# A change to a kernel

A Trainium2 kernel in Tile. Each change is traced through the code before it is run; then its result is given, and at the end why.

## The inputs

From the reference program:

~~~python
D_MODEL = 1024
BATCH = 1
SEQ = 256
DEPTH = 2
HEAD_DIM = 64
A_HEADS = 6
A_KV_HEADS = 2
B_HEADS = 6
C_HEADS = 4
C_KV_HEADS = 2
MIX_WIDTH = HEAD_DIM * (A_HEADS + B_HEADS + C_HEADS)
PROJ_WIDTHS = (A_HEADS * HEAD_DIM, A_KV_HEADS * HEAD_DIM, A_KV_HEADS * HEAD_DIM,
               B_HEADS * HEAD_DIM, B_HEADS * HEAD_DIM, B_HEADS * HEAD_DIM,
               C_HEADS * HEAD_DIM, C_KV_HEADS * HEAD_DIM, C_KV_HEADS * HEAD_DIM)
PROJ_WIDTH = sum(PROJ_WIDTHS)
ROPE_THETA = 10000.0
GRID_W = 64
Q_BLOCK = 128
DILATED_PATTERNS = ((128, 1), (512, 4), (2048, 16))
LOCAL_HALF_WINDOW = 128
LOCAL_BLOCK = 128
PEER_HEADS = 8
N_KEYS = 128
N_EXPERTS = N_KEYS * N_KEYS
PEER_TOPK = 16
PEER_DK = 128
PEER_CHUNK = 128
NORM_EPS = 1e-6
NEG_INF = -1e30
ATTN_SCALE = HEAD_DIM ** -0.5
kernel_name = "hybrid_parallel_heads_peer_encoder"
_drawn_inputs = setup_inputs
def setup_inputs(seed: int = 0) -> dict:
    key = jax.random.key(seed)
    ks = jax.random.split(key, 12)
    f32 = jnp.float32
    nrm = lambda k, shape: jax.random.normal(k, shape, dtype=f32)
    return {
        "x": nrm(ks[0], (BATCH, SEQ, D_MODEL)),
        "attn_norm": 1.0 + 0.02 * nrm(ks[1], (DEPTH, D_MODEL)),
        "w_in": nrm(ks[2], (DEPTH, D_MODEL, PROJ_WIDTH)) * D_MODEL ** -0.5,
        "qk_gain": 1.0 + 0.02 * nrm(ks[3], (DEPTH, 3, 2, HEAD_DIM)),
        "sink_logits": 0.5 * nrm(ks[4], (DEPTH, C_HEADS)),
        "out_norm": 1.0 + 0.02 * nrm(ks[5], (DEPTH, MIX_WIDTH)),
        "w_out": nrm(ks[6], (DEPTH, MIX_WIDTH, D_MODEL)) * MIX_WIDTH ** -0.5,
        "ffn_norm": 1.0 + 0.02 * nrm(ks[7], (DEPTH, D_MODEL)),
        "peer_wq": nrm(ks[8], (DEPTH, D_MODEL, PEER_HEADS * PEER_DK)) * D_MODEL ** -0.5,
        "peer_keys": nrm(ks[9], (DEPTH, PEER_HEADS, 2, N_KEYS, PEER_DK // 2)) * (PEER_DK // 2) ** -0.5,
        "peer_u": nrm(ks[10], (DEPTH, N_EXPERTS, D_MODEL)) * D_MODEL ** -0.5,
        "peer_v": nrm(ks[11], (DEPTH, N_EXPERTS, D_MODEL)) * PEER_HEADS ** -0.5,
    }
def setup_inputs(seed=0):
    import zlib
    import numpy as np
    out = dict(_drawn_inputs(seed))
    spreads = {}
    factors = {'sink_logits': 8.0}
    for name, (base, spread) in spreads.items():
        noise = np.random.default_rng([zlib.crc32(name.encode()), seed]).standard_normal(out[name].shape)
        drawn = base * np.exp(spread * noise) if base else spread * noise
        out[name] = __import__('jax').numpy.asarray(drawn.astype(out[name].dtype))
    for name, factor in factors.items():
        out[name] = (out[name] * factor).astype(out[name].dtype)
    return out
~~~

## The kernel

This version passes the check below. Parts that the changes do not touch are left out, as marked.

~~~python
import math
from contextlib import ExitStack
import concourse.bass as bass
import concourse.tile as tile
from concourse import mybir
from concourse._compat import with_exitstack
F32 = mybir.dt.float32
I32 = mybir.dt.int32
BF = mybir.dt.bfloat16
U32 = mybir.dt.uint32
AF = mybir.ActivationFunctionType
OP = mybir.AluOpType
AX = mybir.AxisListType
# ... lines 14 to 19 stand in the diff
NK = 640
C_ID = 0
C_IO = 128
C_BB = 144
# ... lines 24 to 33 stand in the diff
    wp = ctx.enter_context(tc.tile_pool(name="wp", bufs=N8))
    t4 = ctx.enter_context(tc.tile_pool(name="t4", bufs=N4))
    sp = ctx.enter_context(tc.tile_pool(name="sp", bufs=2))
    pp = ctx.enter_context(tc.tile_pool(name="pp", bufs=4, space=PSUM))
    pa = ctx.enter_context(tc.tile_pool(name="pa", bufs=1, space=PSUM))
    def big(name):
        return t4.tile([128, 1024], F32, tag="t4", name=name)
    def slab(name):
        return wp.tile([128, 2048], F32, tag="w8", name=name)
    def bank(tag, name):
        return pa.tile([128, 512], F32, tag=tag, name=name)
    def ps(name):
        return pp.tile([128, 512], F32, tag="ps", name=name)
    X = cp.tile([128, 2, 1024], F32, name="X")
    CON = cp.tile([128, C_END - C_BB], F32, name="CON")
    CI = cp.tile([128, C_BB], F32, name="CI")
    ident = CI[:, C_ID:C_ID + 128]
    iota = CI[:, C_IO:C_IO + 16]
    biasB = CON[:, 0:512].rearrange("p (b k) -> p b k", b=2)
    biasC = CON[:, 512:1024].rearrange("p (b k) -> p b k", b=2)
# ... lines 54 to 60 stand in the diff
    FG = cp.tile([128, 1024], F32, name="FG")
    GA = cp.tile([128, 24], F32, name="GA")
    SK = cp.tile([128, 4], F32, name="SK")
# ... lines 64 to 73 stand in the diff
            return WKV[l][2].rearrange("p (k c) -> p k c", k=8)[:, k, :]
        i = (0 if c0 == 0 else 3) + k // 4
        return WKV[l][i].rearrange("p (k c) -> p k c", k=4)[:, k % 4, :]
    def w_qi(l, k, c):
        return WQI[l][2 * c + k // 4].rearrange("p (k c) -> p k c", k=4)[:, k % 4, :]
    def w_o(l, m, z):
        return WO[l][m // 2].rearrange("p (m c) -> p m c", m=2)[:, m % 2, z * 512:(z + 1) * 512]
    def w_q(l, k, h):
        return WQ[l][h // 2].rearrange("p (k c) -> p k c", k=8)[:, k, (h % 2) * 128:(h % 2) * 128 + 128]
    QG = {}
    def load_small(l):
        if l:
            nc.sync.dma_start(GA, gains[l])
        g = QG[l] = big(f"qkg{l}")
        nc.sync.dma_start(g[:, :768], qkg[l].partition_broadcast(128))
    def load_late(l):
        nc.sync.dma_start(KEYS, keys[l])
        nc.sync.dma_start(SK, sinks[l].partition_broadcast(128))
        nc.sync.dma_start(FG, ffn_gain[l].partition_broadcast(128))
    def rope_tables(l):
        gv = QG[l][:, :768].rearrange("p (w s d) -> p w s d", w=2, s=6)
        for b in range(2):
# ... lines 96 to 122 stand in the diff
        sq = big(f"{name}_sq")
        ss = sp.tile([128, 2], F32, tag="ss", name=f"{name}_ss")
# ... lines 125 to 138 stand in the diff
    RH = {}
    def norm_h(l, b):
# ... lines 141 to 147 stand in the diff
        RH[l, b] = rms_of(X[:, b, :], f"h{l}{b}", f"rh{b}")
    def qk_rope(raw, h0, nh, groups, b, name):
        cs = slice(h0 * 64, (h0 + nh) * 64)
        rawv = raw[:, cs].rearrange("p (h d) -> p h d", d=64)
        t1 = big(f"{name}_t1")
        t2 = big(f"{name}_t2")
        a1 = t1[:, :nh * 64].rearrange("p (h d) -> p h d", d=64)
        a2 = t2[:, :nh * 64].rearrange("p (h d) -> p h d", d=64)
# ... lines 156 to 171 stand in the diff
            for c in range(q):
# ... lines 173 to 191 stand in the diff
            if c0 == 0:
                nc.scalar.activation(raw[:, :512], p, AF.Copy, scale=r)
                yield
                yield from qk_rope(raw, 0, 8, ((0, 2, 1), (2, 6, 3)), b, f"kr{l}{b}")
            elif c0 == 512:
                nc.scalar.activation(raw[:, 512:640], p[:, :128], AF.Copy, scale=r)
                nc.scalar.activation(V[:, b, :128], p[:, 128:256], AF.Copy, scale=r)
                yield
                yield from qk_rope(raw, 8, 2, ((0, 2, 5),), b, f"ks{l}{b}")
            else:
                nc.scalar.activation(V[:, b, 128:], p, AF.Copy, scale=r)
            yield
# ... lines 204 to 210 stand in the diff
    def proj_q(l, b):
        raw = QRAW[l, b] = big(f"qraw{l}{b}")
# ... lines 213 to 219 stand in the diff
                yield
    def rope_q(l, b):
# ... lines 222 to 227 stand in the diff
        yield
    def pair_info(p):
        if p < 3:
            return 0, [(p + 3 * s, s) for s in range(2)]
        if p < 6:
            return 1, [(2 * (p - 3) + s, 2 + 2 * (p - 3) + s) for s in range(2)]
        return 2, [(p - 6 + 2 * s, 8 + s) for s in range(2)]
    KTILE = [0, 0, 0, 1, 2, 3, 4, 4]
    H2, H2T = {}, {}
    GROUPS = ((0, 3), (3, 6), (6, 8))
    RF = {}
    def attn(l, b, filler=None):
        idle = filler is not None
        mix = [(bank(f"acc{z}", f"mix{l}{b}{z}") if idle else ps(f"mix{l}{b}{z}")).rearrange("p (m q) -> p m q", m=4)
               for z in range(2)]
        mT = big(f"mT{l}{b}").rearrange("p (m q) -> p m q", m=8)
        sq = big(f"msq{l}{b}").rearrange("p (m q) -> p m q", m=8)
        SC, PR, PTT, SM = {}, {}, {}, {}
        def scores(g):
            SC[g] = [ps(f"sc{l}{b}{g}{s}") for s in range(2)]
# ... lines 248 to 254 stand in the diff
            m = sp.tile([128, 4], F32, tag="am", name=f"m{l}{b}{g}")
            nm = sp.tile([128, 4], F32, tag="anm", name=f"nm{l}{b}{g}")
            ls = sp.tile([128, 4], F32, tag="als", name=f"l{l}{b}{g}")
            src = {}
            for i in range(2):
                kind, _ = pair_info(2 * g + i)
                for s in range(2):
# ... lines 262 to 294 stand in the diff
            PT = big(f"PT{l}{b}{g}").rearrange("p (t j q) -> p t j q", t=2, j=4)
# ... lines 296 to 302 stand in the diff
            hds = []
            for i in range(2):
                kind, hd = pair_info(2 * g + i)
                hds += [(h % 2, 3 * kind + h // 2, vh, 2 * i + s) for s, (h, vh) in enumerate(hd)]
            lo = [a for a in hds if a[0] == 0]
            hi = [a for a in hds if a[0] == 1]
# ... lines 309 to 315 stand in the diff
        def leave(g):
            m0, m1 = GROUPS[g]
            for a, e in ((m0, min(m1, 4)), (max(m0, 4), m1)):
# ... lines 319 to 325 stand in the diff
        def project(g):
            m0, m1 = GROUPS[g]
            if idle and g == 0:
                pw = pa.tile([128, 1024], F32, tag="hm", name=f"wo{l}{b}{g}")
                pz = [pw[:, 0:512], pw[:, 512:1024]]
            else:
                pz = [ps(f"wo{l}{b}{g}{z}") for z in range(2)]
# ... lines 333 to 354 stand in the diff
                steps(filler, n)
        scores(0)
        yield
        softmax(0)
        yield
        scores(1)
        yield
        softmax(1)
        yield
        divide(0)
        wait(4)
        yield
        if idle:
            keys_t(l, 1, 4, 5)
        values(0)
        scores(2)
        yield
        divide(1)
        softmax(2)
        yield
        pv(0)
        values(1)
        scores(3)
        yield
        divide(2)
# ... lines 380 to 386 stand in the diff
        divide(3)
        yield
        yield from project(0)
        pv(2)
        values(3)
        yield
        leave(1)
        yield
        p1 = project(1)
        next(p1)
        yield
        pv(3)
        yield
        leave(2)
        yield
        yield from p1
        yield from project(2)
# ... lines 404 to 410 stand in the diff
        yield
        RF[l, b] = rms_of(X[:, b, :], f"f{l}{b}", f"rf{b}")
        yield
    def mixer_in(l, b):
# ... lines 415 to 421 stand in the diff
        BEST[l, b] = sp.tile([128, 8, 16], F32, tag="best", name=f"best{l}{b}")
        EF[l, b] = sp.tile([128, 128], F32, tag="ef", name=f"ef{l}{b}", bufs=1)
# ... lines 424 to 442 stand in the diff
        pq = ps(f"rq{nm}")
# ... lines 444 to 450 stand in the diff
        nc.scalar.activation(q2[:, :n * 128], pq[:, :n * 128], AF.Copy)
        yield
        sS = sp.tile([128, 2, 256], F32, tag="sS", name=f"sS{nm}", bufs=1)
# ... lines 454 to 460 stand in the diff
        yield
        val = sp.tile([128, 2, 2, 16], F32, tag="rval", name=f"rv{nm}")[:, :, :n]
        idx = sp.tile([128, 2, 2, 16], U32, tag="ridx", name=f"ri{nm}")[:, :, :n]
        scr = sp.tile([128, 2, 128], F32, tag="rscr", name=f"rscr{nm}", bufs=1)
        pos = sp.tile([128, 2, 16], U32, tag="rpos", name=f"rpos{nm}")[:, :n]
        FX = {}
        for hh in range(n):
            yield from top16(*[(val[:, p, hh, :], idx[:, p, hh, :], sS[:, p, hh * 128:(hh + 1) * 128], scr[:, p, :])
                               for p in range(2)])
            FX[hh] = sp.tile([128, 2, 16, 16], BF, tag="fx", name=f"fx{nm}{hh}")
            for p in range(2):
# ... lines 472 to 481 stand in the diff
            yield from top16((BEST[l, b][:, h0 + hh, :], pos[:, hh, :], c, scr[:, 0, :112]))
        ia = sp.tile([128, 2, 16], I32, tag="ia", name=f"ia{nm}")[:, :n]
# ... lines 484 to 513 stand in the diff
        yield
# ... lines 515 to 526 stand in the diff
    ROW, ACC = {}, {}
    def fetch(l, b, s):
# ... lines 529 to 534 stand in the diff
    def weigh(l, b, s):
        a = ACT[l, b]
        nc.scalar.activation(a[:, s:s + 2], DOT[l, b][:, s:s + 2], AF.Gelu)
        gate = GATE[l, b].rearrange("p h k -> p (h k)")
        for i in range(s, s + 2):
            nc.scalar.activation(a[:, i:i + 1], a[:, i:i + 1], AF.Copy, scale=gate[:, i:i + 1])
        for i in range(s, s + 2):
            d = DG[l, b, i] = sp.tile([128, 128], F32, tag="dg", name=f"dg{l}{b}{i}", bufs=6)
            nc.scalar.activation(d, ident, AF.Copy, scale=a[:, i:i + 1])
    def gather_up(l, b, s):
        for i in range(s, s + 2):
            for h in range(2):
                nc.tensor.matmul(ACC[l, b][h], DG[l, b, i], ROW[l, b, i][:, 1024 + h * 512:1536 + h * 512],
                                 start=(i == 0), stop=(i == 127), skip_group_check=True)
# ... lines 549 to 555 stand in the diff
        DOT[l, b] = sp.tile([128, 128], F32, tag="dot", name=f"dot{l}{b}")
        ACT[l, b] = sp.tile([128, 128], F32, tag="act", name=f"act{l}{b}")
        mixer_in(l, b)
    uv_rows = (uv0, uv1)
    def run(*gens):
        gens = list(gens)
        while gens:
            for g in list(gens):
                if next(g, 0) == 0:
                    gens.remove(g)
    def chain(*gens):
        for g in gens:
            for _ in g:
                yield 1
    def once(f, *a):
        f(*a)
        yield 1
    def steps(gen, n):
        for _ in range(n):
            if next(gen, 0) == 0:
                return
    def rest(gen):
        for _ in gen:
            pass
    HEADS = ((0, 1), (1, 1), (2, 2), (4, 2), (6, 2))
# ... lines 581 to 587 stand in the diff
    load_small(0)
    load(wkv, WKV, 0, "wkv", (3, 4))
# ... lines 590 to 620 stand in the diff
                steps(rq, 1)
# ... lines 622 to 644 stand in the diff
                    rq = chain(*[route(l, 1, *h) for h in HEADS])
                if b == 1 and s == 16 and l + 1 < L:
                    load_small(l + 1)
                    load(wkv, WKV, l + 1, "wkv", range(5))
# ... lines 649 to 656 stand in the diff
                open_block(l, 1)
        rest(bg)
        settle(l, 1)
def _constants():
    import numpy as np
    p = np.arange(128)
    con = np.zeros((128, C_END), np.float32)
    con[:, C_ID:C_ID + 128] = np.eye(128, dtype=np.float32)
    con[:, C_IO:C_IO + 16] = np.arange(16)
    k = np.arange(256)
    bB = np.zeros((128, 2, 256), np.float32)
    bC = np.zeros((128, 2, 256), np.float32)
    tab = np.zeros((128, 2, 4, 64), np.float32)
    e = np.arange(64)
    f64 = (10000.0 ** (-np.arange(0, 64, 2) / 64.0)).astype(np.float32)
    f32 = (10000.0 ** (-np.arange(0, 32, 2) / 32.0)).astype(np.float32)
    for b in range(2):
        q = (p + 128 * b)[:, None]
        d = np.abs(q - k[None, :])
        cnt = np.zeros((128, 256))
        for w, r in ((128, 1), (512, 4), (2048, 16)):
            half = w // (2 * r)
            cnt += (d % r == 0) & (d // r <= half)
        bB[:, b] = np.where(cnt > 0, np.log(np.maximum(cnt, 1)), -1e30)
        bC[:, b] = np.where(d <= 128, 0.0, -1e30)
        pos = (p + 128 * b).astype(np.float32)[:, None]
        row, col = np.floor(pos / 64), pos % 64
        angA = np.where(e[None, :] < 32, row, col).astype(np.float32) * f32[e % 16][None, :]
        ang1 = pos * f64[e % 32][None, :]
        sgA = np.where(e % 32 < 16, -1.0, 1.0)
        sg1 = np.where(e < 32, -1.0, 1.0)
        tab[:, b, 0] = np.cos(angA.astype(np.float64))
        tab[:, b, 1] = np.sin(angA.astype(np.float64)) * sgA
        tab[:, b, 2] = np.cos(ang1.astype(np.float64))
        tab[:, b, 3] = np.sin(ang1.astype(np.float64)) * sg1
    con[:, C_BB:C_BB + 512] = bB.reshape(128, 512)
    con[:, C_BC:C_BC + 512] = bC.reshape(128, 512)
    con[:, C_TAB:C_TAB + 512] = tab.reshape(128, 512)
    return con
def kernel(x, attn_norm, w_in, qk_gain, sink_logits, out_norm, w_out, ffn_norm, peer_wq, peer_keys,
           peer_u, peer_v):
    import numpy as np
    import concourse.bacc as _bacc
    from concourse.bass_utils import run_bass_kernel_spmd as _run
    A = [np.asarray(t) for t in (x, attn_norm, w_in, qk_gain, sink_logits, out_norm, w_out, ffn_norm,
                                 peer_wq, peer_keys, peer_u, peer_v)]
    x, attn_norm, w_in, qk_gain, sink_logits, out_norm, w_out, ffn_norm, peer_wq, peer_keys, peer_u, peer_v = A
    L = w_in.shape[0]
    b = np.cumsum([0, 384, 128, 128, 384, 384, 384, 256, 128, 128])
    qa, ka, va, qb, kb, vb, qc, kc, vc = [w_in[:, :, b[i]:b[i + 1]] for i in range(9)]
    def heads(t, order):
        s = t.reshape(L, 1024, -1, 64)[:, :, order]
# ... lines 709 to 712 left out
    wkv = np.concatenate([ka, kb, kc, va, vb, vc], axis=2)
    wkv = np.concatenate([slabs(wkv[:, :, :512], 512, 4), slabs(wkv[:, :, 512:768], 256, 8),
                          slabs(wkv[:, :, 768:], 512, 4)], axis=1)
    wqi = slabs(np.concatenate([heads(qa, [0, 3, 1, 4, 2, 5]), qb, heads(qc, [0, 2, 1, 3])], axis=2), 512, 4)
    uv = [np.concatenate([peer_u[l], peer_v[l]], axis=1) for l in range(2)]
    keys = peer_keys.transpose(0, 2, 4, 1, 3).reshape(L, 128, 8, 128)
    gains = np.concatenate([attn_norm.reshape(L, 8, 128).transpose(0, 2, 1),
                            out_norm.reshape(L, 8, 128).transpose(0, 2, 1),
                            ffn_norm.reshape(L, 8, 128).transpose(0, 2, 1)], axis=2)
# ... lines 722 to 724 left out
    gs = np.concatenate([g[:, 0:2][:, :, swA], g[:, 2:][:, :, sw1]], axis=1)
    qkg = np.concatenate([g, gs], axis=1).reshape(L, 768)
    arrays = {
        "x": x.reshape(256, 1024), "wkv": wkv, "wqi": wqi, "w_out": slabs(w_out, 1024, 2),
# ... lines 729 to 732 left out
    feeds, args = {}, []
    for name, a in arrays.items():
        a = np.ascontiguousarray(a)
        feeds[f"in_{name}_dram"] = a
        args.append(nc.dram_tensor(f"in_{name}_dram", a.shape, mybir.dt.from_np(a.dtype), kind="ExternalInput").ap())
    args.append(nc.dram_tensor("out_0_dram", (256, 1024), F32, kind="ExternalOutput").ap())
    with tile.TileContext(nc) as tc:
        tile_trunk(tc, *args)
    r = _run(nc, [feeds], core_ids=[0])
    return r.results[0]["out_0_dram"].reshape(1, 256, 1024)
~~~

## The check

Each version is built for the chip and then run in the instruction-level simulator with its race detector on. The run must end, and the outputs must be finite and agree with the reference within bounds. A version can fail by a data race, a semaphore race, a deadlock, NaN or inf, wrong values, a read of memory that it has not written, or a refusal by the build. The simulator fills memory that was never written with NaN and refuses most reads of bytes that still belong to an earlier tile. Tile gives a tile its slot at its first write; tiles of one tag take their slots in the order in which the code first writes them, while other ready work may be reordered; a deadlock over slots is found when the kernel is built.

## Change 1, to the kernel above

~~~diff
--- before.py
+++ after.py
@@ -14,6 +14,8 @@
 PSUM = bass.MemoryType.PSUM
 NEG = -3.0e38
 N8 = 15
+DVE_SHARE = 1.15
+PE_SHARE = 0.72
 N4 = 9
 EPS = 1e-6
 NKV = 1280
@@ -24,10 +26,26 @@
 C_BC = 656
 C_TAB = 1168
 C_END = 1680
+class Meter:
+    def __init__(self, engine, base, column):
+        self.engine, self.base, self.column, self.spent = engine, base, column, 0.0
+    def __getattr__(self, name):
+        f = getattr(self.engine, name)
+        def issue(*args, **kw):
+            n = 0
+            for a in (*args, *kw.values()):
+                shape = getattr(a, "shape", None)
+                if shape is not None:
+                    n = max(n, math.prod(shape[1:]))
+            self.spent += self.base + self.column * n
+            return f(*args, **kw)
+        return issue
 @with_exitstack
 def tile_trunk(ctx: ExitStack, tc: tile.TileContext, x, wkv, wq_in, w_out, wq, keys, uv0, uv1,
                cons, qkg, sinks, gains, ffn_gain, out):
     nc = tc.nc
+    dve = Meter(nc.vector, 0.09, 1 / 960)
+    pe = Meter(nc.tensor, 0.0, 4 / 2400)
     L = wkv.shape[0]
     ctx.enter_context(tc.manual_schedule())
     cp = ctx.enter_context(tc.tile_pool(name="cp", bufs=1))
@@ -54,7 +72,7 @@
     tab = CON[:, 1024:1536].rearrange("p (b t d) -> p b t d", b=2, t=4)
     iox = cp.tile([128, 16, 16], BF, name="iox")
     ones = cp.tile([128, 1], F32, name="ones")
-    nc.vector.memset(ones, 1.0)
+    dve.memset(ones, 1.0)
     KT = cp.tile([128, 5, 256], F32, name="KT")
     V = cp.tile([128, 2, NK], F32, name="V")
     KEYS = cp.tile([128, 8, 128], F32, name="KEYS")
@@ -64,10 +82,12 @@
     RT = cp.tile([128, 2, 2, 6, 64], F32, name="RT")
     QT = cp.tile([128, 8, 128], F32, name="QT")
     WKV, WQI, WO, WQ = {}, {}, {}, {}
-    def load(src, dst, l, name, tiles):
+    def load(src, dst, l, name, tiles, parts=1):
         for i in tiles:
             t = slab(f"{name}{l}_{i}")
-            nc.sync.dma_start(t, src[l, i])
+            for z in range(parts):
+                cs = slice(z * (2048 // parts), (z + 1) * (2048 // parts))
+                nc.sync.dma_start(t[:, cs], src[l, i, :, cs])
             dst.setdefault(l, []).append(t)
     def w_kv(l, k, c0, n):
         if n == 256:
@@ -96,27 +116,27 @@
             for m in range(3):
                 for w in range(2):
                     t = 2 * (m > 0) + w
-                    nc.vector.tensor_tensor(
+                    dve.tensor_tensor(
                         out=RT[:, b, w, 2 * m:2 * m + 2, :], in0=gv[:, w, 2 * m:2 * m + 2, :],
                         in1=tab[:, b, t:t + 1, :].to_broadcast([128, 2, 64]), op=OP.mult)
-                    nc.vector.tensor_scalar(RT[:, b, w, 2 * m, :], RT[:, b, w, 2 * m, :],
+                    dve.tensor_scalar(RT[:, b, w, 2 * m, :], RT[:, b, w, 2 * m, :],
                                             0.125, None, OP.mult)
     def rsqrt(a, n, name, tag="rs_r"):
         t = sp.tile([128, n], I32, tag="rs_i", name=f"{name}_i")
         w = sp.tile([128, n], F32, tag="rs_w", name=f"{name}_w")
         h = sp.tile([128, n], F32, tag="rs_h", name=f"{name}_h")
         r = sp.tile([128, n], F32, tag=tag, name=f"{name}_r")
-        nc.vector.tensor_scalar(t, a.bitcast(I32), 1, None, OP.logical_shift_right)
-        nc.vector.tensor_scalar(h, a, -0.5, None, OP.mult)
-        nc.vector.tensor_scalar(t, t, -1.0, float(0x5F3759DF), OP.mult, OP.add)
+        dve.tensor_scalar(t, a.bitcast(I32), 1, None, OP.logical_shift_right)
+        dve.tensor_scalar(h, a, -0.5, None, OP.mult)
+        dve.tensor_scalar(t, t, -1.0, float(0x5F3759DF), OP.mult, OP.add)
         src = t.bitcast(F32)
         for _ in range(3):
             if n == 1:
-                nc.vector.scalar_tensor_tensor(out=w, in0=src, scalar=h[:, 0:1], in1=src, op0=OP.mult, op1=OP.mult)
+                dve.scalar_tensor_tensor(out=w, in0=src, scalar=h[:, 0:1], in1=src, op0=OP.mult, op1=OP.mult)
             else:
-                nc.vector.tensor_tensor(out=w, in0=src, in1=src, op=OP.mult)
-                nc.vector.tensor_tensor(out=w, in0=w, in1=h, op=OP.mult)
-            nc.vector.scalar_tensor_tensor(out=r, in0=w, scalar=1.5, in1=src, op0=OP.add, op1=OP.mult)
+                dve.tensor_tensor(out=w, in0=src, in1=src, op=OP.mult)
+                dve.tensor_tensor(out=w, in0=w, in1=h, op=OP.mult)
+            dve.scalar_tensor_tensor(out=r, in0=w, scalar=1.5, in1=src, op0=OP.add, op1=OP.mult)
             src = r
         return r
     def rms_of(src, name, tag="rs_r"):
@@ -125,14 +145,14 @@
         for z in range(2):
             nc.scalar.activation(sq[:, z * 512:(z + 1) * 512], src[:, z * 512:(z + 1) * 512], AF.Square,
                                  scale=1.0 / 32, accum_out=ss[:, z:z + 1])
-        nc.vector.tensor_scalar(ss[:, 0:1], ss[:, 0:1], ss[:, 1:2], EPS, OP.add, OP.add)
+        dve.tensor_scalar(ss[:, 0:1], ss[:, 0:1], ss[:, 1:2], EPS, OP.add, OP.add)
         return rsqrt(ss[:, 0:1], 1, name, tag)
     def transposes(src, n, dst_evac, name):
         for j0 in range(0, n, 4):
             m = min(4, n - j0)
             p = ps(f"{name}_{j0}")
             for j in range(m):
-                nc.tensor.transpose(p[:, j * 128:(j + 1) * 128],
+                pe.transpose(p[:, j * 128:(j + 1) * 128],
                                     src[:, (j0 + j) * 128:(j0 + j + 1) * 128], ident)
             dst_evac(j0, m, p[:, :m * 128].rearrange("p (j t) -> p j t", t=128))
     HT = {}
@@ -141,7 +161,7 @@
         h = big(f"hT{l}{b}")
         HT[l, b] = h.rearrange("p (k t) -> p k t", k=8)
         def ev(j0, m, p):
-            nc.vector.tensor_tensor(out=HT[l, b][:, j0:j0 + m, :], in0=p,
+            dve.tensor_tensor(out=HT[l, b][:, j0:j0 + m, :], in0=p,
                                     in1=GA[:, j0:j0 + m].unsqueeze(2).to_broadcast([128, m, 128]),
                                     op=OP.mult)
         transposes(X[:, b, :], 8, ev, f"hTp{l}{b}")
@@ -156,16 +176,16 @@
         nc.scalar.activation(t1[:, :nh * 64], raw[:, cs], AF.Square, scale=0.125)
         ss = sp.tile([128, nh], F32, tag="qss", name=f"{name}_ss")
         yield
-        nc.vector.tensor_reduce(out=ss, in_=a1, axis=AX.X, op=OP.add)
-        nc.vector.tensor_scalar(ss, ss, EPS, None, OP.add)
+        dve.tensor_reduce(out=ss, in_=a1, axis=AX.X, op=OP.add)
+        dve.tensor_scalar(ss, ss, EPS, None, OP.add)
         yield
         r = rsqrt(ss, nh, f"{name}_r")
         yield
-        nc.vector.tensor_tensor(out=rawv, in0=rawv, in1=r.unsqueeze(2).to_broadcast([128, nh, 64]),
+        dve.tensor_tensor(out=rawv, in0=rawv, in1=r.unsqueeze(2).to_broadcast([128, nh, 64]),
                                 op=OP.mult)
         yield
         for f, n, s in groups:
-            nc.vector.tensor_tensor(out=a1[:, f:f + n, :], in0=rawv[:, f:f + n, :],
+            dve.tensor_tensor(out=a1[:, f:f + n, :], in0=rawv[:, f:f + n, :],
                                     in1=RT[:, b, 0, s:s + 1, :].to_broadcast([128, n, 64]), op=OP.mult)
             q = 2 if s < 2 else 1
             e = 32 // q
@@ -173,19 +193,21 @@
                 for z in range(2):
                     o = c * 32 + z * e
                     i = c * 32 + (1 - z) * e
-                    nc.vector.tensor_tensor(out=a2[:, f:f + n, o:o + e], in0=rawv[:, f:f + n, i:i + e],
+                    dve.tensor_tensor(out=a2[:, f:f + n, o:o + e], in0=rawv[:, f:f + n, i:i + e],
                                             in1=RT[:, b, 1, s:s + 1, o:o + e].to_broadcast([128, n, e]),
                                             op=OP.mult)
             yield
-        nc.vector.tensor_tensor(out=rawv, in0=a1, in1=a2, op=OP.add)
+        dve.tensor_tensor(out=rawv, in0=a1, in1=a2, op=OP.add)
     KRAW = {}
     KCH = ((0, 512), (512, 256), (768, 512))
-    def proj_kv(l, b):
-        raw = KRAW[l, b] = big(f"kraw{l}{b}")
-        for c0, n in KCH:
+    def proj_kv(l, b, pieces=KCH):
+        if (l, b) not in KRAW:
+            KRAW[l, b] = big(f"kraw{l}{b}")
+        raw = KRAW[l, b]
+        for c0, n in pieces:
             p = ps(f"pkv{l}{b}{c0}")
             for k in range(8):
-                nc.tensor.matmul(p[:, :n], HT[l, b][:, k, :], w_kv(l, k, c0, n), start=(k == 0), stop=(k == 7))
+                pe.matmul(p[:, :n], HT[l, b][:, k, :], w_kv(l, k, c0, n), start=(k == 0), stop=(k == 7))
                 if k % 2 == 1:
                     yield
             r = RH[l, b][:, 0:1]
@@ -204,7 +226,7 @@
     def keys_t(l, b, j0, j1):
         p = ps(f"kT{l}{b}{j0}")[:, :(j1 - j0) * 128]
         for j in range(j0, j1):
-            nc.tensor.transpose(p[:, (j - j0) * 128:(j - j0 + 1) * 128],
+            pe.transpose(p[:, (j - j0) * 128:(j - j0 + 1) * 128],
                                 KRAW[l, b][:, j * 128:(j + 1) * 128], ident)
         nc.scalar.activation(KT[:, j0:j1, b * 128:(b + 1) * 128], p.rearrange("p (j t) -> p j t", t=128), AF.Copy)
     QRAW = {}
@@ -213,7 +235,7 @@
         for c in range(2):
             p = ps(f"pq{l}{b}{c}")
             for k in range(8):
-                nc.tensor.matmul(p, HT[l, b][:, k, :], w_qi(l, k, c),
+                pe.matmul(p, HT[l, b][:, k, :], w_qi(l, k, c),
                                  start=(k == 0), stop=(k == 7))
                 if k == 7:
                     nc.scalar.activation(raw[:, c * 512:(c + 1) * 512], p, AF.Copy, scale=RH[l, b][:, 0:1])
@@ -222,6 +244,8 @@
         raw = QRAW[l, b]
         yield from qk_rope(raw, 0, 16, ((0, 6, 0), (6, 6, 2), (12, 4, 4)), b, f"qr{l}{b}")
         yield
+    def queries_t(l, b):
+        raw = QRAW[l, b]
         def ev(j0, m, p):
             nc.scalar.activation(QT[:, j0:j0 + m, :], p, AF.Copy)
         transposes(raw, 8, ev, f"qT{l}{b}")
@@ -248,7 +272,7 @@
             for i in range(2):
                 pr = 2 * g + i
                 for s in range(2):
-                    nc.tensor.matmul(SC[g][s][:, i * 256:(i + 1) * 256], QT[s * 64:(s + 1) * 64, pr, :],
+                    pe.matmul(SC[g][s][:, i * 256:(i + 1) * 256], QT[s * 64:(s + 1) * 64, pr, :],
                                      KT[s * 64:(s + 1) * 64, KTILE[pr], :], start=True, stop=True)
         def softmax(g):
             P = PR[g] = big(f"P{l}{b}{g}").rearrange("p (j k) -> p j k", j=4)
@@ -262,33 +286,33 @@
                     j = 2 * i + s
                     sv = SC[g][s][:, i * 256:(i + 1) * 256]
                     if kind == 0:
-                        nc.vector.tensor_reduce(out=m[:, j:j + 1], in_=sv, axis=AX.X, op=OP.max)
+                        dve.tensor_reduce(out=m[:, j:j + 1], in_=sv, axis=AX.X, op=OP.max)
                         src[j] = sv
                     else:
                         bias = (biasB if kind == 1 else biasC)[:, b, :]
-                        nc.vector.tensor_tensor_reduce(out=P[:, j, :], in0=sv, in1=bias, scale=1.0,
+                        dve.tensor_tensor_reduce(out=P[:, j, :], in0=sv, in1=bias, scale=1.0,
                                                        scalar=NEG, op0=OP.add, op1=OP.max,
                                                        accum_out=m[:, j:j + 1])
                         src[j] = P[:, j, :]
             if g == 3:
-                nc.vector.tensor_tensor(out=m, in0=m, in1=SK, op=OP.max)
-            nc.vector.tensor_scalar(nm, m, -1.0, None, OP.mult)
+                dve.tensor_tensor(out=m, in0=m, in1=SK, op=OP.max)
+            dve.tensor_scalar(nm, m, -1.0, None, OP.mult)
             for j in range(4):
                 nc.scalar.activation(P[:, j, :], src[j], AF.Exp, bias=nm[:, j:j + 1], scale=1.0,
                                      accum_out=ls[:, j:j + 1])
             es = None
             if g == 3:
                 es = sp.tile([128, 4], F32, tag="aes", name=f"es{l}{b}")
-                nc.vector.tensor_tensor(out=es, in0=SK, in1=nm, op=OP.add)
+                dve.tensor_tensor(out=es, in0=SK, in1=nm, op=OP.add)
                 nc.scalar.activation(es, es, AF.Exp)
             SM[g] = ls, es
         def divide(g):
             P = PR[g]
             ls, es = SM[g]
             if es is not None:
-                nc.vector.tensor_tensor(out=ls, in0=ls, in1=es, op=OP.add)
-            nc.vector.reciprocal(ls, ls)
-            nc.vector.tensor_tensor(out=P, in0=P, in1=ls.unsqueeze(2).to_broadcast([128, 4, 256]),
+                dve.tensor_tensor(out=ls, in0=ls, in1=es, op=OP.add)
+            dve.reciprocal(ls, ls)
+            dve.tensor_tensor(out=P, in0=P, in1=ls.unsqueeze(2).to_broadcast([128, 4, 256]),
                                     op=OP.mult)
         def values(g):
             P = PR[g]
@@ -296,7 +320,7 @@
             for t in range(2):
                 p = ps(f"pt{l}{b}{g}{t}")
                 for j in range(4):
-                    nc.tensor.transpose(p[:, j * 128:(j + 1) * 128], P[:, j, t * 128:(t + 1) * 128], ident)
+                    pe.transpose(p[:, j * 128:(j + 1) * 128], P[:, j, t * 128:(t + 1) * 128], ident)
                 nc.scalar.activation(PT[:, t, :, :], p.rearrange("p (j q) -> p j q", j=4), AF.Copy)
             PTT[g] = PT
         def pv(g):
@@ -309,7 +333,7 @@
             for pair in zip(lo, hi):
                 for t in range(2):
                     for o, mt, vh, j in pair:
-                        nc.tensor.matmul(mix[mt // 4][o * 64:o * 64 + 64, mt % 4, :], V[:, t, vh * 64:(vh + 1) * 64],
+                        pe.matmul(mix[mt // 4][o * 64:o * 64 + 64, mt % 4, :], V[:, t, vh * 64:(vh + 1) * 64],
                                          PTT[g][:, t, j, :], start=(t == 0), stop=(t == 1),
                                          skip_group_check=True)
         RM = {}
@@ -319,7 +343,7 @@
                 if a >= e:
                     continue
                 src = mix[a // 4][:, a % 4:a % 4 + e - a, :]
-                nc.vector.tensor_tensor(out=mT[:, a:e, :], in0=src,
+                dve.tensor_tensor(out=mT[:, a:e, :], in0=src,
                                         in1=GA[:, 8 + a:8 + e].unsqueeze(2).to_broadcast([128, e - a, 128]),
                                         op=OP.mult)
                 nc.scalar.activation(sq[:, a:e, :], src, AF.Square)
@@ -333,22 +357,22 @@
             def norm():
                 t = ps(f"mss{l}{b}{g}")
                 for m in range(m0, m1):
-                    nc.tensor.matmul(t[:, 0:1], sq[:, m, :], ones, start=(m == m0), stop=(m == m1 - 1))
+                    pe.matmul(t[:, 0:1], sq[:, m, :], ones, start=(m == m0), stop=(m == m1 - 1))
                 ss = sp.tile([128, 1], F32, tag="mss", name=f"mssb{l}{b}{g}")
-                nc.vector.tensor_scalar(ss, t[:, 0:1], 1.0 / (128 * (m1 - m0)), EPS, OP.mult, OP.add)
+                dve.tensor_scalar(ss, t[:, 0:1], 1.0 / (128 * (m1 - m0)), EPS, OP.mult, OP.add)
                 return rsqrt(ss, 1, f"mr{l}{b}{g}")
             if g == 2:
                 r = norm()
             for z in range(2):
                 for m in range(m0, m1):
-                    nc.tensor.matmul(pz[z], mT[:, m, :], w_o(l, m, z),
+                    pe.matmul(pz[z], mT[:, m, :], w_o(l, m, z),
                                      start=(m == m0), stop=(m == m1 - 1))
                 if g < 2 and z == 0:
                     r = norm()
                 yield
             for z in range(2):
                 xs = X[:, b, z * 512:(z + 1) * 512]
-                nc.vector.scalar_tensor_tensor(out=xs, in0=pz[z], scalar=r[:, 0:1], in1=xs,
+                dve.scalar_tensor_tensor(out=xs, in0=pz[z], scalar=r[:, 0:1], in1=xs,
                                                op0=OP.mult, op1=OP.add)
         def wait(n):
             if idle:
@@ -380,7 +404,6 @@
         softmax(3)
         yield
         pv(1)
-        wait(1)
         values(2)
         yield
         leave(0)
@@ -404,7 +427,7 @@
         h2t = big(f"h2T{l}{b}").rearrange("p (k t) -> p k t", k=8)
         H2T[l, b] = h2t
         def ev(j0, m, p):
-            nc.vector.tensor_tensor(out=h2t[:, j0:j0 + m, :], in0=p,
+            dve.tensor_tensor(out=h2t[:, j0:j0 + m, :], in0=p,
                                     in1=GA[:, 16 + j0:16 + j0 + m].unsqueeze(2).to_broadcast([128, m, 128]),
                                     op=OP.mult)
         transposes(X[:, b, :], 8, ev, f"h2Tp{l}{b}")
@@ -415,7 +438,7 @@
         H2[l, b] = pa.tile([128, 1024], F32, tag="hm", name=f"h2p{l}{b}")
         for z in range(2):
             hs = slice(z * 512, (z + 1) * 512)
-            nc.vector.scalar_tensor_tensor(out=H2[l, b][:, hs], in0=X[:, b, hs], scalar=RF[l, b][:, 0:1],
+            dve.scalar_tensor_tensor(out=H2[l, b][:, hs], in0=X[:, b, hs], scalar=RF[l, b][:, 0:1],
                                            in1=FG[:, hs], op0=OP.mult, op1=OP.mult)
     BEST, EF, EI, DOT, DONE, GATE, ACT = {}, {}, {}, {}, {}, {}, {}
     def route_alloc(l, b):
@@ -424,19 +447,19 @@
         GATE[l, b] = sp.tile([128, 8, 16], F32, tag="gate", name=f"gate{l}{b}")
     def top16(*lists):
         for val, idx, src, scr in lists:
-            nc.vector.max(out=val[:, 0:8], in_=src)
+            dve.max(out=val[:, 0:8], in_=src)
         yield
         for val, idx, src, scr in lists:
-            nc.vector.match_replace(out=scr, in_to_replace=val[:, 0:8], in_values=src, imm_value=NEG)
+            dve.match_replace(out=scr, in_to_replace=val[:, 0:8], in_values=src, imm_value=NEG)
         yield
         for val, idx, src, scr in lists:
-            nc.vector.max(out=val[:, 8:16], in_=scr)
+            dve.max(out=val[:, 8:16], in_=scr)
         yield
         for val, idx, src, scr in lists:
-            nc.vector.max_index(out=idx[:, 0:8], in_max=val[:, 0:8], in_values=src)
+            dve.max_index(out=idx[:, 0:8], in_max=val[:, 0:8], in_values=src)
         yield
         for val, idx, src, scr in lists:
-            nc.vector.max_index(out=idx[:, 8:16], in_max=val[:, 8:16], in_values=scr)
+            dve.max_index(out=idx[:, 8:16], in_max=val[:, 8:16], in_values=scr)
         yield
     def route(l, b, h0, n):
         nm = f"{l}{b}{h0}"
@@ -444,7 +467,7 @@
         for hh in range(n):
             h = h0 + hh
             for k in range(8):
-                nc.tensor.matmul(pq[:, hh * 128:(hh + 1) * 128], w_q(l, k, h),
+                pe.matmul(pq[:, hh * 128:(hh + 1) * 128], w_q(l, k, h),
                                  H2T[l, b][:, k, :], start=(k == 0), stop=(k == 7))
             yield
         q2 = sp.tile([128, 256], F32, tag="q2", name=f"q2{nm}", bufs=1)
@@ -454,7 +477,7 @@
         pk = [ps(f"rs{nm}{p}") for p in range(2)]
         for hh in range(n):
             for p in range(2):
-                nc.tensor.matmul(pk[p][:, hh * 128:(hh + 1) * 128], q2[p * 64:(p + 1) * 64, hh * 128:(hh + 1) * 128],
+                pe.matmul(pk[p][:, hh * 128:(hh + 1) * 128], q2[p * 64:(p + 1) * 64, hh * 128:(hh + 1) * 128],
                                  KEYS[p * 64:(p + 1) * 64, h0 + hh, :], start=True, stop=True)
         for p in range(2):
             nc.scalar.activation(sS[:, p, :n * 128], pk[p][:, :n * 128], AF.Copy, scale=RF[l, b][:, 0:1])
@@ -472,10 +495,10 @@
                 nc.scalar.activation(FX[hh][:, p], idx[:, p, hh, :].unsqueeze(2).to_broadcast([128, 16, 16]),
                                      AF.Copy, scale=128.0 if p == 0 else 1.0)
             c = sp.tile([128, 112], F32, tag="rc", name=f"rc{nm}{hh}")
-            nc.vector.tensor_tensor(out=c[:, :64].rearrange("p (a b) -> p a b", a=4),
+            dve.tensor_tensor(out=c[:, :64].rearrange("p (a b) -> p a b", a=4),
                                     in0=val[:, 0, hh, 0:4].unsqueeze(2).to_broadcast([128, 4, 16]),
                                     in1=val[:, 1, hh, :].unsqueeze(1).to_broadcast([128, 4, 16]), op=OP.add)
-            nc.vector.tensor_tensor(out=c[:, 64:].rearrange("p (a b) -> p a b", a=12),
+            dve.tensor_tensor(out=c[:, 64:].rearrange("p (a b) -> p a b", a=12),
                                     in0=val[:, 0, hh, 4:16].unsqueeze(2).to_broadcast([128, 12, 4]),
                                     in1=val[:, 1, hh, 0:4].unsqueeze(1).to_broadcast([128, 12, 4]), op=OP.add)
             yield
@@ -484,30 +507,30 @@
         ib = sp.tile([128, 2, 16], I32, tag="ib", name=f"ib{nm}")[:, :n]
         aw = sp.tile([128, 2, 16], F32, tag="aw", name=f"aw{nm}")[:, :n]
         ab = sp.tile([128, 2, 2, 16], BF, tag="ab", name=f"ab{nm}")[:, :, :n]
-        nc.vector.tensor_scalar(ia, pos.bitcast(I32), 4, None, OP.logical_shift_right)
-        nc.vector.tensor_scalar(ib, pos, 48.0, -48.0, OP.max, OP.add)
-        nc.vector.tensor_scalar(ib, ib, 2, None, OP.logical_shift_right)
-        yield
-        nc.vector.tensor_tensor(out=aw, in0=ia, in1=ib, op=OP.max)
-        nc.vector.tensor_copy(ab[:, 0], aw)
+        dve.tensor_scalar(ia, pos.bitcast(I32), 4, None, OP.logical_shift_right)
+        dve.tensor_scalar(ib, pos, 48.0, -48.0, OP.max, OP.add)
+        dve.tensor_scalar(ib, ib, 2, None, OP.logical_shift_right)
+        yield
+        dve.tensor_tensor(out=aw, in0=ia, in1=ib, op=OP.max)
+        dve.tensor_copy(ab[:, 0], aw)
         t1 = sp.tile([128, 2, 16], F32, tag="rt1", name=f"rt1{nm}")[:, :n]
-        nc.vector.tensor_scalar(t1, aw, 4.0, 48.0, OP.mult, OP.add)
-        nc.vector.scalar_tensor_tensor(out=t1, in0=aw, scalar=16.0, in1=t1, op0=OP.mult, op1=OP.min)
-        nc.vector.tensor_tensor(out=ab[:, 1], in0=pos, in1=t1, op=OP.subtract)
+        dve.tensor_scalar(t1, aw, 4.0, 48.0, OP.mult, OP.add)
+        dve.scalar_tensor_tensor(out=t1, in0=aw, scalar=16.0, in1=t1, op0=OP.mult, op1=OP.min)
+        dve.tensor_tensor(out=ab[:, 1], in0=pos, in1=t1, op=OP.subtract)
         yield
         cs = slice(16 * h0, 16 * (h0 + n))
         for hh in range(n):
             eq = sp.tile([128, 2, 16, 16], BF, tag="eq", name=f"eq{nm}{hh}", bufs=1)
-            nc.vector.tensor_tensor(out=eq, in0=ab[:, :, hh, :].unsqueeze(2).to_broadcast([128, 2, 16, 16]),
+            dve.tensor_tensor(out=eq, in0=ab[:, :, hh, :].unsqueeze(2).to_broadcast([128, 2, 16, 16]),
                                     in1=iox.unsqueeze(1).to_broadcast([128, 2, 16, 16]), op=OP.is_equal)
             yield
-            nc.vector.tensor_tensor(out=eq, in0=eq, in1=FX[hh], op=OP.mult)
+            dve.tensor_tensor(out=eq, in0=eq, in1=FX[hh], op=OP.mult)
             yield
-            nc.vector.tensor_reduce(out=EF[l, b][:, 16 * (h0 + hh):16 * (h0 + hh) + 16],
+            dve.tensor_reduce(out=EF[l, b][:, 16 * (h0 + hh):16 * (h0 + hh) + 16],
                                     in_=eq.rearrange("p w x k -> p k (w x)"), axis=AX.X, op=OP.add)
             yield
-        ei = sp.tile([128, 32], I32, tag="ei", name=f"ei{nm}", bufs=4)
-        nc.vector.tensor_copy(ei[:, :16 * n], EF[l, b][:, cs])
+        ei = sp.tile([128, 32], I32, tag="ei", name=f"ei{nm}", bufs=6)
+        dve.tensor_copy(ei[:, :16 * n], EF[l, b][:, cs])
         for hh in range(n):
             EI[l, b, h0 + hh] = ei[:, 16 * hh:16 * hh + 16]
         DONE.setdefault((l, b), set()).update(range(h0, h0 + n))
@@ -515,12 +538,12 @@
         g = GATE[l, b][:, h0:h0 + n, :]
         best = BEST[l, b][:, h0:h0 + n, :]
         s = sp.tile([128, 2], F32, tag="gs", name=f"gs{nm}")[:, :n]
-        nc.vector.tensor_tensor(out=g, in0=best, in1=best[:, :, 0:1].to_broadcast([128, n, 16]), op=OP.subtract)
+        dve.tensor_tensor(out=g, in0=best, in1=best[:, :, 0:1].to_broadcast([128, n, 16]), op=OP.subtract)
         nc.scalar.activation(g, g, AF.Exp)
         yield
-        nc.vector.tensor_reduce(out=s, in_=g, axis=AX.X, op=OP.add)
-        nc.vector.reciprocal(s, s)
-        nc.vector.tensor_tensor(out=g, in0=g, in1=s.unsqueeze(2).to_broadcast([128, n, 16]), op=OP.mult)
+        dve.tensor_reduce(out=s, in_=g, axis=AX.X, op=OP.add)
+        dve.reciprocal(s, s)
+        dve.tensor_tensor(out=g, in0=g, in1=s.unsqueeze(2).to_broadcast([128, n, 16]), op=OP.mult)
         GATED.setdefault((l, b), set()).update(range(h0, h0 + n))
         yield
     GATED = {}
@@ -529,6 +552,8 @@
         t = ROW[l, b, s] = slab(f"uv{l}{b}{s}")
         nc.gpsimd.indirect_dma_start(out=t, out_offset=None, in_=uv_rows[l],
                                      in_offset=bass.IndirectOffsetOnAxis(ap=EI[l, b, s // 16][:, s % 16:s % 16 + 1], axis=0))
+    def dots(l, b, s):
+        t = ROW[l, b, s]
         nc.vector.scalar_tensor_tensor(out=t[:, :1024], in0=t[:, :1024], scalar=1.0, in1=H2[l, b], op0=OP.mult,
                                        op1=OP.mult, accum_out=DOT[l, b][:, s:s + 1])
     DG = {}
@@ -549,7 +574,7 @@
     def settle(l, b):
         for z in range(2):
             xs = X[:, b, z * 512:(z + 1) * 512]
-            nc.vector.tensor_tensor(out=xs, in0=xs, in1=ACC[l, b][z], op=OP.add)
+            dve.tensor_tensor(out=xs, in0=xs, in1=ACC[l, b][z], op=OP.add)
             if l == L - 1:
                 nc.sync.dma_start(out[b * 128:(b + 1) * 128, z * 512:(z + 1) * 512], xs)
     def open_block(l, b):
@@ -581,7 +606,7 @@
     nc.sync.dma_start(X[:, 0, :], x[0:128, :])
     nc.sync.dma_start(CI, cons[:, :C_BB])
     nc.sync.dma_start(GA, gains[0])
-    load(wkv, WKV, 0, "wkv", (0, 1))
+    load(wkv, WKV, 0, "wkv", (0, 1), 2)
     nc.sync.dma_start(X[:, 1, :], x[128:256, :])
     load(wkv, WKV, 0, "wkv", (2,))
     nc.sync.dma_start(CON[:, 1024:], cons[:, C_TAB:])
@@ -590,31 +615,34 @@
     load(wq_in, WQI, 0, "wqi", range(4))
     nc.sync.dma_start(CON[:, :1024], cons[:, C_BB:C_TAB])
     load_late(0)
-    nc.vector.tensor_copy(iox, iota.unsqueeze(2).to_broadcast([128, 16, 16]))
+    dve.tensor_copy(iox, iota.unsqueeze(2).to_broadcast([128, 16, 16]))
     norm_h(0, 0)
     kv = proj_kv(0, 0)
     steps(kv, 4)
     norm_h(0, 1)
     rope_tables(0)
-    run(kv)
+    rest(kv)
     rest(proj_q(0, 0))
-    rp = rope_q(0, 0)
+    rest(rope_q(0, 0))
     keys_t(0, 0, 0, 4)
     keys_t(0, 0, 4, 5)
     for l in range(L):
         if l:
             norm_h(l, 1)
         load(w_out, WO, l, "wo", range(4))
-        kv = proj_kv(l, 1)
+        rest(proj_kv(l, 1, KCH[:2]))
         if l == 0:
-            run(kv, rp)
-        else:
-            rest(kv)
+            rest(queries_t(0, 0))
+        keys_t(l, 1, 0, 4)
+        values1 = proj_kv(l, 1, KCH[2:])
+        at = attn(l, 0, values1)
+        steps(at, 5)
+        rest(values1)
         load(wq, WQ, l, "wq", range(4))
-        keys_t(l, 1, 0, 4)
+        rest(at)
+        open_block(l, 0)
+        route_alloc(l, 0)
         pq1 = proj_q(l, 1)
-        rest(attn(l, 0, pq1))
-        route_alloc(l, 0)
         rq = chain(*[route(l, 0, *h) for h in HEADS])
         def routed(h, b):
             while len(GATED.get((l, b), ())) < min(h + 1, 8):
@@ -622,23 +650,31 @@
         while 0 not in DONE.get((l, 0), ()):
             steps(rq, 1)
             steps(pq1, 1)
+        bg = chain(pq1, rope_q(l, 1), queries_t(l, 1), attn(l, 1))
+        fetch(l, 0, 0)
         rest(pq1)
-        open_block(l, 0)
-        bg = chain(rope_q(l, 1), attn(l, 1))
+        routed(1, 0)
         for b in range(2):
             ACC[l, b] = [bank(f"acc{z}", f"acc{l}{b}{z}") for z in range(2)]
+            d0, p0 = dve.spent, pe.spent
             for s in range(128):
                 routed(min(s // 16 + 1, 7) if s % 16 else s // 16, b)
-                fetch(l, b, s)
+                if b or s:
+                    fetch(l, b, s)
+                dots(l, b, s)
                 if b == 1 and s == 1:
                     settle(l, 0)
-                steps(rq, 2)
-                steps(bg, 1)
+                turn = 0
+                while dve.spent - d0 < DVE_SHARE * (s + 1) and pe.spent - p0 < PE_SHARE * (s + 1):
+                    gens = (rq, bg) if turn % 2 == 0 else (bg, rq)
+                    if next(gens[0], 0) == 0 and next(gens[1], 0) == 0:
+                        break
+                    turn += 1
                 if s % 2:
                     weigh(l, b, s - 1)
                     if s > 1:
                         gather_up(l, b, s - 3)
-                if b == 0 and s == 96:
+                if b == 0 and s == 100:
                     rest(bg)
                     rest(rq)
                     route_alloc(l, 1)
@@ -649,8 +685,8 @@
                     rope_tables(l + 1)
                     bg = chain(once(norm_h, l + 1, 0), proj_kv(l + 1, 0), once(keys_t, l + 1, 0, 0, 4),
                                once(keys_t, l + 1, 0, 4, 5), once(load, wq_in, WQI, l + 1, "wqi", range(4)),
-                               once(load_late, l + 1), proj_q(l + 1, 0), rope_q(l + 1, 0))
-                if b == 1 and s == 64:
+                               once(load_late, l + 1), proj_q(l + 1, 0), rope_q(l + 1, 0), queries_t(l + 1, 0))
+                if b == 1 and s == 72:
                     rest(rq)
             gather_up(l, b, 126)
             if b == 0:
~~~

### Trace

1. Hunks in order.
- `DVE_SHARE`, `PE_SHARE`, `Meter`: build-time counters wrapping `nc.vector` and `nc.tensor`.
- `nc.vector.` to `dve.`, `nc.tensor.` to `pe.`: same arguments.
- `load(..., parts)`: slab DMA split by columns; tag `w8`.
- `proj_kv(l, b, pieces)`: reuses `KRAW[l, b]`; tags `t4`, `ps`.
- `queries_t` split from `rope_q`: writes `QT`.
- `wait(1)` removed from `attn`.
- `ei` bufs 4 to 6.
- `dots` split from `fetch`: reads `H2`, writes `DOT`.
- Prologue: `parts=2`, `rest(kv)`, `rest(rope_q(0, 0))`.
- Layer head: V piece becomes the filler; `wq` load moved; `open_block` earlier; `pq1` runs after `attn(l, 0)`.
- Gather loop: metered stepping; drains at s=100 and s=72.

2. `Meter` forwards with `return f(*args, **kw)`, so engines and operands are unchanged. With `parts=2`, the slices are 0:1024 and 1024:2048, which cover the slab. `ei` grows by 2 × 32 × 4 = 256 bytes per partition.

3. `run` against `rest`. `run` removes a generator when `next(g, 0) == 0`; a bare `yield` gives None, which is not 0, so both drain fully. In the metered `while`, `rq` and `bg` are chains yielding 1. Each turn advances a finite generator or breaks, so the loop ends.

4. Is V of block 1 complete before its first read? `proj_kv(l, 1, KCH[:2])` writes `raw[:, :640]` and `V[:, 1, :128]`. `values1` writes `V[:, b, 128:]`. `steps(at, 5)` runs `scores(0)`, `softmax(0)`, `scores(1)`, `softmax(1)`, then `divide(0); wait(4)`. The four filler steps issue k=0..7, yielding at k=1,3,5,7. `rest(values1)` then issues the evacuation. `pv(0)`, the first reader of `V`, comes in step 8. `rest(values1)` closes this, and it also makes the removed `wait(1)` unnecessary. The second call does not allocate: `if (l, b) not in KRAW`.

5. `ps` slots (4) in that window. SC0 takes two and is released by `softmax(0)`. SC1 takes two and is released by `softmax(1)`. `pkv..768` reuses the first SC0 slot and is evacuated before step 6. `keys_t(l, 1, 4, 5)`, `values(0)` and `scores(2)` each need a slot whose readers are already issued. No cycle arises.

6. `KT` and `QT`. Scores 0..2 use `KTILE` 0,0,0,1,2,3, written by `keys_t(l, 1, 0, 4)` before `attn`. Tile 4 is first read in `scores(3)`, after step 6. For `QT`, layer 0 has `rest(queries_t(0, 0))`, block 1 has it in `bg` after `rope_q`, and the next layer has it last in the chain, drained by `rest(bg)`.

7. `t4` slots (9) in layer 0. kraw00 has its readers `keys_t(0,0,..)` issued in the prologue. During `proj_kv(0,1,KCH[:2])` the live tiles are hT01, qraw00, kraw01, t1 and t2, which is 5. In `attn(l, 0)`, hT(l,1) lives throughout, as most or all of `proj_q(l, 1)` comes later both before and after the change, and qraw(l,1) is not yet written. After step 5 the live tiles are hT1, kraw1, P0 and P1. Later: hT1, mT, sq, up to three P and two PT, at most 8. During `attn(l, 1)` in `bg`, h2T(l,0) replaces hT1, giving the same count.

8. `w8` slots (15) at the layer head, l=0. wkv 5 + wqi 4 + wo 4 = 13. wkv 0..2 are released after `KCH[:2]`, wkv 3,4 after `rest(values1)`. `load(wq, ...)` follows that line, so 8 + 4 = 12 are live. `fetch(l, 0, 0)` makes at most 13, and the last wqi reads are issued before it, in the `while` loop.

9. Block 0 gathers. wo (4) stays until `attn(l, 1)` ends and wq (4) until block 1's routing ends, leaving 7 for rows. At odd s, rows s-3..s are live until `gather_up(l, b, s - 3)`; fetch s+1 finds s-1 and s live. The peak is 4 rows, 12 in all. If the pool hands slots out in rotation rather than by release, the prologue order matters. Stage 1A allocates from a free pool, so counting suffices.

10. Block 1 gathers, l=0. At s=16, wkv 5 + wq 4 + rows 4 = 13. Does `once(load, wq_in, ...)` push this to 17? It follows `proj_kv(l + 1, 0)`, but wkv is read again by `proj_kv(l + 1, 1)` next layer, so wkv stays live. With wqi the count is 9 + rows 4 = 13 only if wq is free. If wq were still live, the total would be 17. The wqi DMA would then wait on the sync queue for route matmuls. Those matmuls need the order checked.

11. Timing of that load. `rq` for block 1 starts at b=0, s=100. A two-head route has about 2+2+2×11+2+6+3 ≈ 37 steps, a one-head route about 23, so 2×23 + 3×37 ≈ 157 in all. The last wq read is at about step 122. Most route steps cost 0.1 to 0.7 on the DVE meter, and the whole of `rq` costs about 8 heads × 6 = 50. Over s=100..127, `bg` is empty and the budget is cumulative: `dve.spent - d0 < DVE_SHARE * (s + 1)`. Block 0's work (rest of `rq` about 40, `rope_q` about 8, `attn` about 20, norms) is about 75, below 1.15 × 101 = 116. PE work is about 90 matmul-equivalents summing near 50, below 0.72 × 101 = 73. At s=101 the slack is about 40 DVE and 20 PE, growing by 1.15 per trip. Block 1's routing, about 50 DVE and 16 PE, therefore finishes near s=110 of block 0. On these estimates wq is free well before b=1, s=16.

12. The early routing raises another question, for `ei`. Block 0 holds 5 tiles, one per `HEADS` entry. They are released after fetches s=15, 31, 63, 95 and 127. At s>100 only the last is live, and block 1 adds 5, giving 6 = `bufs=6`. In block 0, all 5 fit. `EF` has `bufs=1`; its block 0 readers are issued by `rest(rq)` before `route_alloc(l, 1)`. `BEST` and `GATE` have 2 slots, one per block.

13. `load_late(l + 1)` rewrites `KEYS`, `SK` and `FG`. If block 1's routing were unissued, it would read the next layer's keys. By step 11 it is complete by then. `FG` is read by `open_block(l, 1)` at the end of block 0. `load_small(l + 1)` rewrites `GA` after `rest(bg)` at s=100.

14. Bank `hm` (bufs 1). `wo{l}00` is read in `project(0)` inside `rest(at)`, then `open_block(l, 0)` writes `H2`. `RF[l, 0]` is set at the end of `attn`. `attn(l, 1)` has no filler, so it uses `ps`, not `hm` or `acc`. `dots(l, 0, 0)` follows `open_block`. `fetch(l, 0, 0)` reads `EI[l, 0, 0]` after `0 in DONE`, and `if b or s` skips the duplicate fetch.

15. `ps` under interleaving. `attn(l, 1)` holds two mix tiles; SC takes two more across a yield, and a route's `pq` or `pk` may be written between. `pq` held across yields plus mix 2 plus SC 2 would be 5. SC(2) is written before `pv(0)`; `scores(3)` follows `pv(0)` with only mix0 written. mix1 is first written in `pv(2)`, head tiles 4 and up. With strict alternation, `rq` has about 130 steps left, against about 12 + 1 of `bg` before `attn` and 30 in it, so overlap occurs. At `scores(3)`: mix0, SC 2, `pq` = 4. A route's two `pk` written right after `scores(3)` would wait for `softmax(3)`'s reads of its scores, issued one step later on DVE. A `dve.max` of that route, which reads `sS`, would close a cycle if it stood ahead of those reads in DVE's written order, which `tc.manual_schedule()` keeps. A cycle then depends on the exact alignment, which the omitted yields decide; the printed lines do not force it.

16. No fault is certain. The possible one is a slot deadlock from step 15's alignment. The riskiest new access is `pv(1)` reading `V[:, 1, 128:]`, closed by `rest(values1)`. The forecast is a pass, with deadlock the main alternative.

Verdict before the run: it passes the check (chance of passing: 62 in 100).

### Result

The version passed the check. It also gave the right result on a Trainium2 chip.

## Why change 1 passed

A near version deadlocked:

~~~text
DeadlockException: Deadlock detected!
Tile uv00113_3238 (needed by I-3241, InstDMACopy from kernel.py::553) is waiting for a slot of tag 'w8' of pool 'wp' (bufs=15); all of that tag's slots are held by uv00100_2659, uv00101_2667, uv00102_3125, uv00103_3133, uv00104_3149, uv00105_3154, uv00106_3170, uv00107_3175, uv00108_3191, uv00109_3196, uv00110_3212, uv00111_3217, uv00112_3233, uv0098_2638, uv0099_2643.
Tile ei014_3006 (needed by I-3007, InstTensorCopy from kernel.py::41) is waiting for a slot of tag 'ei' of pool 'sp' (bufs=4); all of that tag's slots are held by ei006_2362, ei010_2732, ei011_2800, ei012_2903.
[cut]
~~~

From that version to this one:

~~~diff
--- before.py
+++ after.py
@@ -530,5 +530,5 @@
                                     in_=eq.rearrange("p w x k -> p k (w x)"), axis=AX.X, op=OP.add)
             yield
-        ei = sp.tile([128, 32], I32, tag="ei", name=f"ei{nm}", bufs=4)
+        ei = sp.tile([128, 32], I32, tag="ei", name=f"ei{nm}", bufs=6)
         dve.tensor_copy(ei[:, :16 * n], EF[l, b][:, cs])
         for hh in range(n):
~~~

The riskiest place is tag `ei`. With metered stepping, block 1's routing can run ahead from `if b == 0 and s == 100`, while block 0's gathers still read their indices.

The rule comes from the code and the message. A tile keeps its slot until its last reader, and `ei` for heads 6 and 7 is read by `fetch` up to s=127. Block 1 writes one `ei` per `HEADS` entry, five in all, so the need is 1 + 5 = 6. `bufs=6` meets it exactly.

In the near version with `bufs=4`, `ei014_3006` waits while `ei006`, `ei010`, `ei011` and `ei012` hold the slots. That copy blocks VectorE, whose instructions `tc.manual_schedule()` keeps in the written order. The later `dots` therefore never run, and rows `uv0098` to `uv00112`, 15 tiles, fill `w8`. `uv00113` gets no slot, so fetch 127 never comes and `ei006` is never released. The message is cut, so the link through `dots` is likely rather than named.

The kernel before the change also had `bufs=4`. There `steps(rq, 2)` allowed about 62 steps over s=97..127, likely too few to reach the fourth route's `ei` before fetch 127 (not run alone).

The trace in hindsight. The forecast was right. Step 12 decided it: `ei006` live past s=100 plus five block 1 tiles gives 6 = `bufs=6`, and the near version's message shows `ei006` still live beside block 1's tiles, with four slots too few (five was not run). Step 11 holds as well, since `w8` held only rows there, so wq was already released in block 0.

Step 11's step counts are slightly high. A two-head route yields 2+1+1+2×11+2+6+3 = 37, which is right. A one-head route yields 1+1+1+11+2+3+3 = 22, not "about 23". The total is 155, not 157, and the last wq read is at step 44+74+2 = 120, not about 122. Its finish near s=110 also looks late: in the message `ei010_2732` to `ei014_3006` all fall between `uv00101_2667` and `uv00102_3125`, so the fourth of the five routes reached its `ei` within trip s=101.

Steps 7, 11 and 15 rested on estimates. Step 15's counts are high: by the end of `routed(1, 0)`, `rq` has already run 44 steps, so it has 111 left, not about 130; `rope_q` yields 8 times, not about 12; `attn` yields 23 times, not 30. Its alignment is not decided by omitted yields, since all of them are printed; it is set by the metered loop, which restarts with `rq` at each s. The build and the pass settle step 15's `ps` cycle and the `t4` count of step 7.

To carry over. When a change lets a producer generator run further ahead of its consumer loop, recount each small tag's live tiles at the new furthest lead, including the previous block's tile that is still being read. A short tag can stall an in-order engine queue ahead of the very reads that would free it.
